# A change to a kernel

A Trainium2 kernel in raw Bass. Each change is traced through the code before it is run; then its result is given, and at the end why.

## The inputs

From the reference program:

~~~python
D_MODEL = 1024
BATCH = 1
SEQ = 512
DEPTH = 1
SB_HEADS = 8
SB_HEAD_DIM = 64
SB_WIDTH = SB_HEADS * SB_HEAD_DIM
SB_BLOCK = 128
POOL_WINDOWS = (2, 4, 8, 16)
POOL_GROUPS = 4
POOL_GROUP_DIM = 64
POOL_WIDTH = POOL_GROUPS * POOL_GROUP_DIM
GM_GROUPS = 4
GM_GROUP_DIM = 64
GM_WIDTH = GM_GROUPS * GM_GROUP_DIM
GM_CHUNK = 128
N_BRANCH = 3
D_FF = 4 * D_MODEL
RMS_EPS = 1e-6
IN_SIZES = (SB_WIDTH, SB_WIDTH, SB_WIDTH, POOL_WIDTH, GM_WIDTH, GM_WIDTH, N_BRANCH * D_MODEL)
D_IN = sum(IN_SIZES)
IN_SPLITS = tuple(int(s) for s in np.cumsum(IN_SIZES)[:-1])
GRID_W = 64
CTX_LEN = 256
N_MOD = 6
DIFF_HEADS = 4
DIFF_DH = 64
DIFF_VD = 2 * DIFF_DH
ATTN_WIDTH = DIFF_HEADS * DIFF_VD
HY_WIDTH = D_MODEL - ATTN_WIDTH
HY_ORDER = 2
HY_DIRS = 2
HY_EMB_DIM = 33
HY_BANDS = (HY_EMB_DIM - 1) // 2
HY_FILTER_ORDER = 64
HY_DECAY_TARGET = 1e-2
HY_FAST_DECAY_PCT = 0.3
HY_SLOW_DECAY_PCT = 1.5
Q_COLS = DIFF_HEADS * 2 * DIFF_DH
K_COLS = Q_COLS
V_COLS = ATTN_WIDTH
D_FF_2 = 2816
def setup_inputs(seed=0):
    out = dict(first_inputs(seed))
    for name, value in second_inputs(seed + 1).items():
        if name != "x":
            out[name + "_2"] = value
    return out
def setup_inputs(seed=0):
    import zlib
    import numpy as np
    out = dict(_drawn_inputs(seed))
    spreads = {}
    factors = {'gm_gain': 4.725,
     'b_spatial': 3.06,
     'ctx_2': 5.292,
     'c_ctx_2': 3.176,
     'b_mod_2': 7.126,
     'norm_mix_2': 8.0,
     'norm_ffn_2': 8.0,
     'lam_q1_2': 64.0,
     'lam_k1_2': 8.0,
     'lam_q2_2': 23.056,
     'lam_k2_2': 8.0,
     'subln_2': 40.313,
     'hy_conv_b_2': 43.025,
     'hy_b1_2': 3.642,
     'hy_b2_2': 2.741,
     'hy_freq_2': 8.0,
     'hy_norm_2': 39.978,
     'ffn_conv_b_2': 44.365,
     'final_norm_2': 2.799}
    for name, (base, spread) in spreads.items():
        noise = np.random.default_rng([zlib.crc32(name.encode()), seed]).standard_normal(out[name].shape)
        drawn = base * np.exp(spread * noise) if base else spread * noise
        out[name] = __import__('jax').numpy.asarray(drawn.astype(out[name].dtype))
    for name, factor in factors.items():
        out[name] = (out[name] * factor).astype(out[name].dtype)
    return out
~~~

## The kernel

This version passes the check below. Parts that the changes do not touch are left out, as marked.

~~~python
import numpy as np
import concourse.bass as bass
from concourse import mybir
from concourse.alu_op_type import AluOpType as ALU
from contextlib import ExitStack
F32 = mybir.dt.float32
F32R = mybir.dt.float32r
ACT = mybir.ActivationFunctionType
P = 128
S = 512
D = 1024
CHUNK = 2048
# ... lines 13 to 144 left out
class Waits:
    def __init__(self, engine, signal):
        self.engine, self.find, self.past = engine, signal, {}
    def wait_ge(self, name, n):
        s, before = self.find(name)
# ... lines 150 to 156 stand in the diff
          "rt": (("n1", 4), ("gm", 1), ("no", 4), ("nc", 1), ("nf", 4), ("n5", 1), ("n4", 4), ("nl", 4)),
          "rx": (("n2", 4), ("n3", 4)),
          "xn": (("n1", 4), ("n2", 4), ("nc", 2), ("n3", 4), ("n5", 4), ("n4", 4)),
          "hi": (("n1", 8), ("n2", 8), ("nc", 2), ("n3", 8), ("n5", 4), ("n4", 16)),
          "lo": (("n1", 8), ("n2", 8), ("n3", 6), ("n5", 4), ("n4", 12)),
# ... lines 162 to 164 left out
BEFORE_IT = {f"{n}_{kind}": (kind, sum(k for _, k in names[:i]))
             for kind, names in SHARED.items() for i, (n, _) in enumerate(names)}
CHAINS = {"p_turn": (("p_n1", 8), ("p_n2", 8), ("p_nc", 4), ("p_n3", 8), ("p_n5", 4), ("p_n4", 8)),
# ... lines 168 to 170 left out
          "p_score": (("p_sc", 24), ("p_ds", 16)),
          "p_weight": (("p_lk", 24), ("p_dt", 16)),
# ... lines 173 to 179 stand in the diff
          "v_side": (("f_red", 21), ("tap_mul", 16), ("pg_pool", 4), ("gm_nv", 4), ("mx_z", 2)),
          "v_gate": (("eg_raw", 6), ("eg_mul", 4), ("ef_v", 8), ("g_mul", 18)),
# ... lines 182 to 184 left out
          "v_narrow": (("ff_sq", 32), ("uc_v", 154), ("fin_y", 3)),
# ... lines 186 to 192 stand in the diff
          "a_narrow": (("ff_relu", 32), ("up_a", 22), ("fin_a", 1)),
# ... lines 194 to 216 left out
def program(nc, a):
    ctx = ExitStack()
    with ctx:
        base = (nc.sbuf_base + 63) // 64 * 64
        names, sems, BANK = {}, {}, {}
        def at(name, kb, shape, dt=F32):
            names[name] = names.get(name, 0) + 1
            return nc.alloc_sbuf_tensor_at(f"{name}_{names[name]}", shape, dt, offset=base + int(kb * 1024))
# ... lines 225 to 229 left out
        def sem(name):
            return signal(name)[0]
# ... lines 232 to 235 left out
        WT = [at("wt", 3 * i, [P, 6, P]) for i in range(2)]
# ... lines 237 to 247 left out
        CT, ZC = at("ct", 184, [P, 2, D]), at("zc", 40, [P, 8, 256])
# ... lines 249 to 262 stand in the diff
        XN3, XN4 = at("xn3", 168, [P, 4, S]), at("xn4", 96, [P, 4, D])
# ... lines 264 to 269 left out
        CST = at("cst", 200, [P, 4, P])
# ... lines 271 to 274 left out
        SMT = at("small", 206.125, [P, 160])
        SRT = at("smallring", 206.75, [P, 128])
        WPT = at("wpool", 207.25, [P, 2, 64])
        RD = at("rd", 207.25, [P, 32])
        PS = ctx.enter_context(nc.psum_tensor("PS", [P, 8, S], F32))
        IDENT, ONES = (CST[:, i, :] for i in range(2))
# ... lines 281 to 283 left out
        MOD, MODC, SILU = SMT[:, 0:48], SMT[:, 48:64], SMT[:, 64:80]
        AX, AC, AFF = SMT[:, 80:88], SMT[:, 88:96], SMT[:, 96:104]
        LAM, SUBG, LR, SUBR = SMT[:, 104:105], SMT[:, 105:106], SMT[:, 106:110], SMT[:, 110:158]
        N1, NG, NO, N2 = SRT[:, 0:16], SRT[:, 16:32], SRT[:, 32:56], SRT[:, 56:72]
        NF, N3, NC = SRT[:, 72:96], SRT[:, 0:16], SRT[:, 16:24]
        ND = [SRT[:, 96 + 8 * i:104 + 8 * i] for i in range(4)]
# ... lines 290 to 294 left out
        def f32(x):
            return x.bitcast(F32)
# ... lines 297 to 299 left out
        R0 = RD[:, :].rearrange("p (n m) -> p m n", m=2)[:, 0, :]
# ... lines 301 to 311 left out
        DIFF = [(h, qb) for h in range(4) for qb in range(4)]
# ... lines 313 to 349 left out
        def tensor_program(engine):
# ... lines 351 to 356 left out
            def bank(key, s, n, among=None):
                among = among or turns[0]
                i = place.get(among, -1) + 1
                place[among] = i
                b = among[i % len(among)]
                if drained[b] is not None:
                    e.wait_ge(drained[b][0], drained[b][1])
                drained[b] = (s, n)
                BANK[key] = b
                return b
            def mm(out, l, r, start, stop):
                return nc.tensor.matmul(out, l, r, start=start, stop=stop, skip_group_check=True)
# ... lines 369 to 376 left out
            def tp(out, in_):
                return nc.tensor.transpose(out, in_, IDENT)
# ... lines 379 to 501 left out
            def second(k):
                if k < 3:
                    filter_layer(k)
                elif k < 11:
                    taps(*divmod(k - 3, 2))
                elif k >= 16:
                    mix(k - 16)
# ... lines 509 to 760 left out
            def diff_scores(n):
                h, qb = DIFF[n]
# ... lines 763 to 766 left out
                for x, c, w in ((0, 0, 512), (1, 512, 256)):
                    for i, (qt, kt) in enumerate(((QTh, KTh), (QTh, KTl), (QTl, KTh))):
                        for m in range(2):
                            pr = slice(64 * m, 64 * m + 64)
                            r = mm(PS[:, 2 * m + x, 0:w], qt[pr, h, qb * P:(qb + 1) * P], kt[pr, h, c:c + w], i == 0, i == 2)
                r.then_inc(sem("p_ds"), 1)
            def diff_turn(n):
# ... lines 774 to 776 left out
                for k in range(6):
                    i = tp(flat[:, k * P:(k + 1) * P], EM[n % 2][0][:, k * P:(k + 1) * P])
                i.then_inc(sem("p_dt"), 1)
            def diff_values(n):
                h, _ = DIFF[n]
                BANK["dv", n] = b = TPAIR[0] + 1
                e.wait_ge("v2_ev", 3)
                e.wait_ge("v2_evv", 3)
# ... lines 785 to 791 stand in the diff
                    bank(("hy", j), "hc_v", 6 * j + 6, RING2)
# ... lines 793 to 796 left out
            RING4, ACC = (0, 1, 2, 3), (4, 5, 6, 7)
            ACC_TURN = ((6, 7, 4, 5), (7, 5, 4, 6))
            def hyena_group(j):
                bank(("hy", j), "hc_v", 6 * j + 6, ACC if j == 10 else RING4)
# ... lines 801 to 803 left out
            def hyena_turn(j):
                b = bank(("ht", j), "u_ev", j + 1, ACC if j == 9 else RING4)
                e.wait_ge("hc_v", 6 * j + 6)
# ... lines 807 to 823 stand in the diff
                else:
# ... lines 825 to 828 left out
                if n < len(DIFF):
# ... lines 830 to 834 left out
                if n:
                    diff_values(n - 1)
            hyena_turn(7)
            def forward(o, f):
                n = 4 * o + f
                for c in range(2):
                    b = bank(("fw", n, c), "pr_v", 6 * n + 4, RING4)
# ... lines 842 to 846 left out
            def backward(o, f):
                n = 4 * o + f
                y = n % 3
                for c in range(2):
                    e.wait_ge("ys_lo", 2 * n + c + 1)
                    for q in range(2):
                        if f == 0:
                            a = 2 * c + q
                            bank(("acc", o, a), *(("ac_q", 2 * o + a - 1) if a > 1 else ("ac_v", 4 * o + 2 * a + 2)),
# ... lines 856 to 858 left out
                i.then_inc(sem("p_bw"), 1)
# ... lines 860 to 871 stand in the diff
                        backward(o, f - 2)
# ... lines 873 to 880 left out
                hyena_turn(8 + 3 * o)
# ... lines 882 to 888 stand in the diff
                    e.wait_ge(*O_READY(c))
# ... lines 890 to 895 left out
            O2, O3 = (O2h, O2l), (O3h, O3l)
            banks0 = [bank(("o2", i), "o2_v", i + 1, RING4) for i in range(4)]
            wide2(0, banks0, [(O2, c) for c in range(4)])
            turn("n5", 4, XN3, "n5_xn", split_out("n5"), "p_n5", ACC)
            wide2(0, banks0, [(O3, c) for c in range(4, 8)])
            def turn_n4(hf, tiles):
                for k in KT:
                    if k % 2 == 0 and tiles[0] == 2 * hf:
                        bank(("n4", hf, k // 2), *Z_HALF(k + 1, hf), RING4 if hf == 0 else tuple(BANK["o2", 4 + i] for i in range(4)))
                    for i in tiles:
                        e.wait_ge("n4_xn", i + 1)
                        c = 256 * (k % 2) + P * (i % 2)
                        m = tp(PS[:, BANK["n4", hf, k // 2], c:c + P], XN4[:, i, k * P:(k + 1) * P])
                    if k % 2 and tiles[-1] == 2 * hf + 1:
                        m.then_inc(sem("p_n4"), 1)
            rows(1, "o2", "o2_v", lambda i: 4 + i + 1, "w_out_2", KT, lambda c: tile(*(O2 if c < 4 else O3), c % 4), "p_o2",
                 among=tuple(BANK["n5", k] for k in range(4)), between=lambda i, j: turn_n4(0, (0, 1)) if (i, j) == (3, 1) else None)
# ... lines 913 to 951 left out
        def scalar_program(engine):
# ... lines 953 to 965 left out
            def tables(name):
                nc.scalar.preload_act_table_set(name)
# ... lines 968 to 981 left out
                act(HTh[:, k, :], PS[:, BANK["n1", k], :], ACT.Copy, scale=pp("g_mix_pre", k)).then_inc(sem("n1_hi"), 1)
# ... lines 983 to 986 left out
            def first(k):
                if k < 4:
                    weights(unit("w_in", 0, 1536 + k * P) + SLOTS - 1)
                    e.wait_ge("p_proj", k + 1)
                    ps = PS[:, BANK["proj", k], :]
# ... lines 992 to 1007 left out
                        **({"scale": 0.125} if j < 4 else {})).then_inc(sem("qk_hi"), 1)
# ... lines 1009 to 1012 left out
            def second(k):
                if k < 3:
                    e.wait_ge("f_red", 7 * k + 7)
                    act(T((4, 5, 4)[k]), T(3), ACT.Sin).then_inc(sem("f_sin"), 1)
                elif k < 11:
                    i, o = divmod(k - 3, 2)
                    if o == 0:
                        e.wait_ge("d_w4", 48)
                        if i:
                            e.wait_ge("tap_mul", 4 * i)
                        act(DEC[:, :], DELT[:, :], ACT.Exp, scale=pp("negt", i)).then_inc(sem("dec"), 1)
                elif k == 13:
                    e.wait_ge("tap_ed", 16)
                    for i in range(4):
                        act(TMP[:, 3 + 2 * (i % 2), 256 * (i // 2):256 * (i // 2) + 256], GV[:, i, :], ACT.Square,
                            accum_out=NG[:, i:i + 1]).then_inc(sem("gm_sq"), 1)
                    root(NG[:, 8:12], NG[:, 0:4], 256, "gm_sq", 4).then_inc(sem("gm_rt"), 1)
                elif k == 14:
                    tables("natural_log_exp_and_others")
                    e.wait_ge("d_f", 80)
                    act(NEG[:, :, :], CST[:, 2:4, :], ACT.Copy).then_inc(sem("neg"), 1)
                elif k >= 16:
                    q = k - 16
                    if q < 2:
                        e.wait_ge("p_mix", q + 1)
                        act(OTh[:, 4 + q, :], PS[:, BANK["mix", q], :], ACT.Copy,
                            scale=pp("pool_scale", q)).then_inc(sem("mx_hi"), 1)
                    else:
                        e.wait_ge("mx_gu", q - 1)
                        act(OTh[:, 4 + q, :], T(3 + 2 * (q - 2)), ACT.Copy).then_inc(sem("mx_hi"), 1)
# ... lines 1043 to 1124 left out
            def square_out(i, n):
# ... lines 1126 to 1128 left out
                act(T(q % 6), PS[:, BANK["out", q], :], ACT.Square,
                    accum_out=NO[:, 2 * i + n:2 * i + n + 1]).then_inc(sem("o_sq"), 1)
# ... lines 1131 to 1159 left out
            for hf in range(2):
# ... lines 1161 to 1180 left out
                def square_fo(i, n):
# ... lines 1182 to 1184 left out
                    act(T(q % 2), half(Y, i, n), ACT.Square,
                        accum_out=NF[:, 2 * i + n:2 * i + n + 1]).then_inc(sem("nf_sq"), 1)
# ... lines 1187 to 1193 left out
            for k in KT:
# ... lines 1195 to 1197 left out
                act(ZC[:, k, :], PS[:, BANK["nc", k // 2], k % 2 * 256:k % 2 * 256 + 256], ACT.Identity,
                    scale=AC[:, k:k + 1], bias=MODC[:, k:k + 1]).then_inc(sem("nc_za"), 1)
# ... lines 1200 to 1207 left out
            for i in range(4):
# ... lines 1209 to 1213 left out
                act(Y[:, i, :], X[:, i, :], ACT.Square, accum_out=N3[:, i:i + 1]).then_inc(sem("n3_sq"), 1)
# ... lines 1215 to 1218 left out
            def shifted(key, kd, w, slots, gain, shift, dh):
                def close(k):
                    e.wait_ge(key + ("_za" if k % 2 else "_zv"), k // 2 + 1)
                    act(dh[:, k, :], T(slots[k % len(slots)], w), ACT.Copy).then_inc(sem(key + "_hi"), 1)
# ... lines 1223 to 1237 left out
            def rope(key, r):
# ... lines 1239 to 1242 left out
                act(T(2 + r % 3), PS[:, BANK[key], :], ACT.Copy).then_inc(sem("rp_cp"), 1)
            def rotated(r):
                e.wait_ge("rp_add", 2 * r + 2)
                dh = QTh[:, r, :] if r < 4 else KTh[:, r - 4, 256:]
                act(dh, T(2 + r % 3), ACT.Copy, **({"scale": 0.125} if r < 4 else {})).then_inc(sem("qk2_hi"), 1)
# ... lines 1248 to 1259 left out
            for m in range(4):
                weights(unit("w_in_2", 0, S + m * P) + SLOTS - 1)
                e.wait_ge("p_kc", m + 1)
                act(KTh[:, m, 0:256], PS[:, BANK["kc", m], :256], ACT.Copy).then_inc(sem("kc_hi"), 1)
# ... lines 1264 to 1269 left out
            for i in V2_TURN:
                if i % 2:
                    continue
                e.wait_ge("p_v2", V2_TURN.index(i) + 1)
# ... lines 1274 to 1288 stand in the diff
                e.wait_ge("p_dv", n - 1)
                b = BANK["dt", n]
                flat = PS[:, b:b + 2, :].rearrange("p a n -> p (a n)")[:, 0:768]
                act(WT[n % 2][:, :, :], flat.rearrange("p (k q) -> p k q", k=6), ACT.Copy).then_inc(sem("wt_ev"), 1)
            def diff_scores(n, m):
# ... lines 1294 to 1297 left out
                act(EM[n % 2][m][:, :], s, ACT.Exp, bias=ND[n % 4][:, m:m + 1],
                    accum_out=ND[n % 4][:, 2 + m:3 + m]).then_inc(sem("df_e"), 1)
            def conv_center(j):
# ... lines 1301 to 1304 left out
                act(T(HSLOT(j)), PS[:, BANK["hy", j], :], ACT.Identity, scale=pp("hy_conv_w_2", 12 + j),
                    bias=pp("hy_conv_b_2", j)).then_inc(sem("hc_a"), 1)
            def hyena_turn(j):
                e.wait_ge("p_ht", j + 1)
                act(U[:, :, j * P:(j + 1) * P], PS[:, BANK["ht", j], :].rearrange("p (i c) -> p i c", i=4),
                    ACT.Copy).then_inc(sem("u_ev"), 1)
            def fold(o, cs):
                e.wait_ge("p_dv", 16)
                for c in cs:
                    e.wait_ge("fd_v", 4 * o + c + 1)
# ... lines 1315 to 1321 stand in the diff
                if n:
                    diff_turn(n - 1)
# ... lines 1324 to 1331 stand in the diff
                        weights(unit("w_in_2", 0, 1536 + n // 2 * P) + SLOTS - 1)
                else:
                    fold(0, (0, 1))
                    hyena_turn(TURN_AT[1][0])
# ... lines 1336 to 1352 stand in the diff
                    e.wait_ge("pr_v", 6 * n + 5 + c)
                    if n >= 3:
                        e.wait_ge("p_bw", n - 2)
                    act(YS[n % 3][0][:, c, :], T(2 + 2 * (n % 2) + c), ACT.Copy).then_inc(sem("ys_hi"), 1)
            for o in range(2):
                for f in range(4):
                    weights(unit("dft_f", 128, f * P, o) + SLOTS - 1)
                    spectral(4 * o + f)
                    if f == 0 and o == 0:
# ... lines 1362 to 1375 stand in the diff
                        weights(unit("dft_i", 0, 0, o) + SLOTS - 1 if f == 2 else unit("dft_i", P, 0, o) + SLOTS - 1)
# ... lines 1377 to 1382 left out
                for i in range(2):
                    e.wait_ge("p_bw", 4 * o + 4)
                    act(T(2 + 3 * i), PS[:, BANK["acc", o, 2 + i], :], ACT.Copy).then_inc(sem("ac_q"), 1)
                if o == 0:
                    fold(1, range(4))
                    weights(unit("w_in_2", 0, 1536 + 9 * P) + SLOTS - 1)
# ... lines 1389 to 1395 stand in the diff
            engine.dma_start(X[:, :, :], a["xs"].rearrange("(t p) d -> p t d", p=P)).then_inc(sem("d_xb"), 16)
            for i in range(4):
                e.wait_ge(*Z_READY(1, i))
                act(XN3[:, i, :], U[:, i, 0:512], ACT.Square, accum_out=N5[:, i:i + 1]).then_inc(sem("n5_sq"), 1)
            root(N5[:, 8:12], N5[:, 0:4], 512, "n5_sq", 4).then_inc(sem("n5_rt"), 1)
            weights(unit("w_out_2", 3 * P, 0) + SLOTS - 1)
            for k in range(4):
                e.wait_ge("p_n5", k + 1)
                act(O3h[:, k, :], PS[:, BANK["n5", k], :], ACT.Copy, scale=pp("hy_norm_2", k)).then_inc(sem("n5_hi"), 1)
            def square_o2(i, n):
                q = 4 * n + i
                e.wait_ge(*X_READY("o2", q))
                e.wait_ge("o2_sq", q - 3)
                act(XN3[:, q % 4, :], half(X, i, n), ACT.Square,
                    accum_out=N4[:, 2 * i + n:2 * i + n + 1]).then_inc(sem("o2_sq"), 1)
            def shifted_half(hf, middle=None):
                c = HALF(hf)
                def close(k):
                    e.wait_ge(*Z_HALF(k, hf))
                    act(HTh[:, k, c], T(4 + k % 4)[:, c], ACT.Copy).then_inc(sem("n4_hi"), 1)
                for k in KT:
                    if k % 4 > 1:
# ... lines 1418 to 1420 left out
                        act(T(4 + k % 4)[:, c], PS[:, BANK["n4", hf, k // 2], HALF(k % 2)], ACT.Identity,
                            scale=AFF[:, k:k + 1], bias=MOD[:, 24 + k:25 + k]).then_inc(sem("n4_za"), 1)
# ... lines 1423 to 1440 left out
            for first_m, count in ((0, 12), (12, 10)):
                for m in range(first_m, first_m + count):
# ... lines 1443 to 1453 left out
                    act(FFh[:, m - first_m, :], z, ACT.Copy).then_inc(sem("ug_hi"), 1)
                if first_m:
                    tables("sqrt_and_others")
                for n in range(2):
                    weights(unit("ffn_w_down_2", (first_m + count - 1) * P, n * S) + SLOTS - 1)
                    for i in range(4 if first_m else 0):
                        q = 4 * n + i
                        if q == 7:
                            for c, s in ((0, 7), (1, 12)):
                                cols = slice(256 * c, 256 * c + 256)
                                e.wait_ge("dn_xv", 2 + c)
                                act(T(3)[:, cols], half(X, 3, 1)[:, cols], ACT.Square,
                                    accum_out=NL[:, s:s + 1]).then_inc(sem("dn_sq"), 1)
# ... lines 1467 to 1474 left out
                        act(T(q % 4), half(X, i, n), ACT.Square,
                            accum_out=NL[:, 2 * i + n:2 * i + n + 1]).then_inc(sem("dn_sq"), 1)
                        if n:
                            root(NL[:, 16 + i:17 + i], NL[:, 8 + i:9 + i], D, "nl_v", 2 * i + 1).then_inc(sem("nl_rt"), 1)
        def vector_program(engine):
            e = Waits(engine, signal)
            tt, ts, stt = nc.vector.tensor_tensor, nc.vector.tensor_scalar, nc.vector.scalar_tensor_tensor
            low, summed = [0], [0]
            def modulation(i, h):
# ... lines 1484 to 1488 left out
                if m < 8:
# ... lines 1490 to 1493 left out
                    stt(TMP[:, 6:8, :].rearrange("p a n -> p (a n)"), r, 1.0, BC[0][:, :], ALU.mult, ALU.mult,
                        accum_out=MODC[:, c:c + 1]).then_inc(sem("mod_acc"), 1)
# ... lines 1496 to 1537 left out
            def filter_layer(l):
                ps, y, n = PS[:, BANK["filt", l], :], T(3), T((4, 5, 4)[l])
# ... lines 1540 to 1565 left out
            def mix(q):
                if q < 2:
                    e.wait_ge("mx_hi", q + 1)
                    stt(OTl[:, 4 + q, :], PS[:, BANK["mix", q], :], pp("pool_scale", q), f32(OTh[:, 4 + q, :]), ALU.mult,
                        ALU.subtract).then_inc(sem("mx_lo"), 1)
# ... lines 1571 to 1573 left out
                if q == 3:
                    for j in range(2):
                        e.wait_ge("mx_hi", j + 3)
                        tt(OTl[:, 6 + j, :], T(3 + 2 * j), f32(OTh[:, 6 + j, :]), ALU.subtract).then_inc(sem("mx_lo"), 1)
            def second(k):
                if k < 3:
                    filter_layer(k)
                elif k < 11:
                    taps(*divmod(k - 3, 2))
                elif k == 12:
                    for i, (pr, j, src) in enumerate(POOLED):
                        e.wait_ge("pg", 13 + i)
                        stt(PT[pr, j, :], src[pr, j, :], pp("invw", j)[pr, :], PT[pr, j, :], ALU.mult,
                            ALU.subtract).then_inc(sem("pg_pool"), 1)
                elif k >= 13:
                    if k == 13:
                        e.wait_ge("gm_rt", 1)
                        nc.vector.reciprocal(NG[:, 12:16], NG[:, 8:12]).then_inc(sem("gm_r"), 1)
                        e.wait_ge("gm_r", 1)
                        e.wait_ge("d_g", 112)
                        for i in range(4):
                            stt(GV[:, i, :], GV[:, i, :], NG[:, 12 + i:13 + i], GMG, ALU.mult,
                                ALU.mult).then_inc(sem("gm_nv"), 1)
                    if k >= 16:
                        mix(k - 16)
            def scores(n):
# ... lines 1600 to 1603 left out
                stt(x, z, 0.0, x, ALU.max, ALU.add).then_inc(sem("sb_sp"), 1)
# ... lines 1605 to 1609 left out
                tt(SPL[h % 2][:, o], x, f32(SPH[h % 2][:, o]), ALU.subtract).then_inc(sem("sb_pl"), 1)
            def values(p):
                h, ss = SB[2 * p]
                if ss[-1] == 0:
                    e.wait_ge("ot_hi", h // 2 + 1)
                    tt(OTl[:, h // 2, :], PS[:, BANK["o", h // 2], :], f32(OTh[:, h // 2, :]),
                       ALU.subtract).then_inc(sem("ot_lo"), 1)
            def early(f):
# ... lines 1618 to 1620 left out
                if part == 3:
                    e.wait_ge("p_eg", g + 1)
                    if g == 5:
                        e.wait_ge("d_tap7", 64)
# ... lines 1625 to 1634 stand in the diff
                if p == 1:
                    for f in EARLY_FIRST:
# ... lines 1637 to 1650 left out
            for m in range(EARLY):
# ... lines 1652 to 1659 left out
                for j, (to, of) in enumerate(TURNED):
                    e.wait_ge("ef_hi", 2 * m + j + 1)
                    tt(MTl[:, m, to], g0[:, of], f32(MTh[:, m, to]), ALU.subtract).then_inc(sem("ef_v"), 1)
            for m in range(EARLY, 8):
# ... lines 1664 to 1672 left out
                for j, (to, of) in enumerate(TURNED):
                    e.wait_ge("g_hi", 2 * q + j + 1)
                    tt(MTl[:, m, to], T(3 * (q % 2))[:, of], f32(MTh[:, m, to]), ALU.subtract).then_inc(sem("g_lo"), 1)
            def total(r, i, s, sq):
                e.wait_ge(sq, 4 + i + 1)
# ... lines 1678 to 1686 left out
            def scaled(key, r, i):
# ... lines 1688 to 1690 left out
                ts(Y[:, i, :], X[:, i, :], r[:, 12 + i:13 + i], None, ALU.mult).then_inc(sem(key + "_xn"), 1)
# ... lines 1692 to 1819 left out
            def rotated(r):
# ... lines 1821 to 1830 left out
                if r < 4:
                    stt(dl, T(2 + r % 3), 0.125, f32(dh), ALU.mult, ALU.subtract).then_inc(sem("qk2_lo"), 1)
                else:
                    tt(dl, T(2 + r % 3), f32(dh), ALU.subtract).then_inc(sem("qk2_lo"), 1)
# ... lines 1835 to 1840 left out
            for m in range(4):
                weights(unit("w_in_2", 0, S + m * P) + SLOTS - 1)
                e.wait_ge("kc_hi", m + 1)
                tt(KTl[:, m, 0:256], PS[:, BANK["kc", m], :256], f32(KTh[:, m, 0:256]), ALU.subtract).then_inc(sem("kc_lo"), 1)
# ... lines 1845 to 1849 left out
            for i in V2_TURN:
# ... lines 1851 to 1853 left out
                ts(V2[:, i, :], PS[:, BANK["v2", i], :], 2.0 ** -10, None, ALU.mult).then_inc(sem("v2_evv"), 1)
# ... lines 1855 to 1857 left out
            tt(lp, lt[:, 0:2, :], lt[:, 2:4, :], ALU.mult).then_inc(sem("lam_v"), 1)
            e.wait_ge("lam_v", 1)
            nc.vector.reduce_sum(LR[:, 0:2], lp, axis=mybir.AxisListType.X).then_inc(sem("lam_v"), 1)
            lam_init = 0.8 - 0.6
            e.wait_ge("lam_e", 1)
            ts(LR[:, 2:4], LR[:, 2:4], 2.0 ** 118, None, ALU.min).then_inc(sem("lam_v"), 1)
            e.wait_ge("lam_v", 3)
            tt(LAM, LR[:, 3:4], LR[:, 2:3], ALU.subtract).then_inc(sem("lam_v"), 1)
            e.wait_ge("lam_v", 4)
            ts(LAM, LAM, lam_init, None, ALU.subtract).then_inc(sem("lam_v"), 1)
            ts(SUBG, pp("subln_2"), 1.0 - lam_init, None, ALU.mult).then_inc(sem("lam_v"), 1)
            def fold(o, cs):
                for c in cs:
# ... lines 1871 to 1878 left out
                    tt(T(2 + c), U[:, i, 0:512], U[:, i + 2, 0:512], ALU.add if c < 2 else ALU.subtract).then_inc(sem("fd_v"), 1)
            def fold_low(o, c):
                e.wait_ge("ed_hi", 4 * o + c + 1)
# ... lines 1882 to 1890 stand in the diff
                for m in range(2):
                    s = PS[:, 2 * m:2 * m + 2, :].rearrange("p a n -> p (a n)")[:, 0:768]
                    nc.vector.reduce_max(r[:, m:m + 1], s, axis=mybir.AxisListType.X, negate=True).then_inc(sem("df_mx"), 1)
            def diff_weights(n):
# ... lines 1895 to 1899 left out
                e.wait_ge("lam_v", 5)
                ts(r[:, 4:5], r[:, 2:3], q[:, 1:2], LAM, ALU.mult, ALU.mult).then_inc(sem("df_r"), 1)
                e.wait_ge("df_r", 2 * n + 2)
                stt(e0, e1, r[:, 4:5], e0, ALU.mult, ALU.add).then_inc(sem("df_w"), 1)
            def hyena_conv(j, steps=range(6)):
                out, ps = T(HSLOT(j)), PS[:, BANK["hy", j], :]
                e.wait_ge("hc_a", j + 1)
                for i in steps:
                    w, do, di = CONV[i]
                    e.wait_ge("hc_v", 6 * j + i)
                    stt(out[:, do], ps[:, di], pp("hy_conv_w_2", 12 * w + j), out[:, do], ALU.mult,
                        ALU.add).then_inc(sem("hc_v"), 1)
            for n in range(len(DIFF) + 1):
                if n < len(DIFF):
                    diff_max(n)
                if n > 1:
                    if n < len(DIFF):
# ... lines 1917 to 1922 left out
                if n < len(DIFF):
                    diff_weights(n)
# ... lines 1925 to 1935 stand in the diff
                k0, k2 = 2 + 2 * (n % 2), 3 + 2 * (n % 2)
# ... lines 1937 to 1944 left out
                tt(T(k0), T(k0), T(6), ALU.subtract).then_inc(sem("pr_v"), 1)
# ... lines 1946 to 1964 stand in the diff
                for f in range(4):
                    weights(unit("dft_f", 128, f * P, o) + SLOTS - 1)
# ... lines 1967 to 1977 stand in the diff
                    acc = PS[:, BANK["acc", o, i], :]
                    for k, t, op in ((3 + 3 * i, i, ALU.add), (4 + 3 * i, i + 2, ALU.subtract)):
# ... lines 1980 to 1985 left out
                if o == 0:
# ... lines 1987 to 1993 stand in the diff
                ts(XN3[:, i, :], U[:, i, 0:512], N5[:, 12 + i:13 + i], None, ALU.mult).then_inc(sem("n5_xn"), 1)
            weights(unit("w_out_2", 3 * P, 0) + SLOTS - 1)
            for k in range(4):
                e.wait_ge("n5_hi", k + 1)
                stt(O3l[:, k, :], PS[:, BANK["n5", k], :], pp("hy_norm_2", k), f32(O3h[:, k, :]), ALU.mult,
                    ALU.subtract).then_inc(sem("n5_lo"), 1)
            def out_2(i, n):
# ... lines 2001 to 2004 left out
                if q >= 4:
                    e.wait_ge(*X_READY("o2", q - 4))
                tt(T(q % 4), PS[:, BANK["o2", q], :], BC[1][:, n * S:(n + 1) * S], ALU.mult).then_inc(sem("o2_v"), 1)
# ... lines 2008 to 2011 left out
            def shifted_half(hf):
                c = HALF(hf)
                def close(k):
# ... lines 2015 to 2017 left out
                    tt(HTl[:, k, c], T(4 + k % 4)[:, c], f32(HTh[:, k, c]), ALU.subtract).then_inc(sem("n4_lo"), 1)
# ... lines 2019 to 2030 left out
            def scaled_n4(i):
                factor(N4, i, "n4_v", "n4_rt")
                ts(XN4[:, i, :], X[:, i, :], N4[:, 20 + i:21 + i], None, ALU.mult).then_inc(sem("n4_xn"), 1)
# ... lines 2034 to 2058 left out
                    tt(z[:, cols], PS[:, BANK[("dn", 12), 7 + c], 0:256], BC[0][:, wide], ALU.mult).then_inc(sem("dn_v"), 1)
# ... lines 2060 to 2073 left out
            for first_m, count in ((0, 12), (12, 10)):
                for m in range(first_m, first_m + count):
                    z, ps = T(m % 4), PS[:, BANK["up", m, 0], :]
# ... lines 2077 to 2109 left out
        def gpsimd_program(engine):
# ... lines 2111 to 2220 left out
            for q in range(32):
                e.wait_ge("ff_hi", q + 1)
                tt(FFl[:, q % 16, :], T(2 + q % 2), f32(FFh[:, q % 16, :]), ALU.subtract).then_inc(sem("ff_lo"), 1)
# ... lines 2224 to 2229 left out
            for i in range(0, 8, 4):
                e.wait_ge("nc_hi", i // 4 + 1)
                tt(HCl[:, i:i + 4, :], ZC[:, i:i + 4, :], f32(HCh[:, i:i + 4, :]), ALU.subtract).then_inc(sem("nc_lp"), 1)
            e.wait_ge("n3_xn", 4)
            weights(unit((1, 1, 3), 0, 0))
            for k in (1, 5):
                e.wait_ge("n3_hi", k + 1)
                tt(HTl[:, k, :], T((5, 6, 7, 4)[k % 4]), f32(HTh[:, k, :]), ALU.subtract).then_inc(sem("n3_lp"), 1)
# ... lines 2238 to 2248 left out
            def fold(o):
# ... lines 2250 to 2258 stand in the diff
            for o in range(2):
                for f in range(4):
                    n = 4 * o + f
                    weights(unit("dft_f", 128, f * P, o) + SLOTS - 1)
                    for c in range(2):
# ... lines 2264 to 2273 stand in the diff
                e.wait_ge("ac_v", 4 * o + 2)
                e.wait_ge("u_ev", 8 if o == 0 else 12)
                tt(U[:, 2, 0:512], T(4), U[:, 2, (o + 1) * S:(o + 2) * S], ALU.mult).then_inc(sem("z_p"), 1)
                if o == 0:
# ... lines 2278 to 2284 stand in the diff
                e.wait_ge("o2_v", q + 1)
                e.wait_ge("d_xb", 16)
                tt(x, x, T(q % 4), ALU.add).then_inc(sem("o2_xp"), 1)
            for hf in range(2):
                for k in (1, 5):
                    c = HALF(hf)
                    e.wait_ge("n4_hi", 8 * hf + k + 1)
                    tt(HTl[:, k, c], T(5)[:, c], f32(HTh[:, k, c]), ALU.subtract).then_inc(sem("n4_lp"), 1)
                    weights(unit("ffn_w_up_2", 0, 0))
            for first_m, count in ((0, 12), (12, 10)):
                for m in range(first_m, first_m + count):
                    e.wait_ge("ug_hi", m + 1)
                    tt(FFl[:, m - first_m, :], T(m % 4), f32(FFh[:, m - first_m, :]), ALU.subtract).then_inc(sem("ug_lo"), 1)
# ... lines 2298 to 2452 left out
def constants():
# ... lines 2454 to 2462 left out
    nf = 16
# ... lines 2464 to 2498 left out
    at = np.arange(256)
# ... lines 2500 to 2526 left out
        at = 0
# ... lines 2528 to 2569 left out
~~~

## The check

Each version is built for the chip and then run in the instruction-level simulator with its race detector on. The run must end, and the outputs must be finite and agree with the reference within bounds. A version can fail by a data race, a semaphore race, a deadlock, NaN or inf, wrong values, a read of memory that it has not written, or a refusal by the build. The simulator fills memory that was never written with NaN and refuses most reads of bytes that still belong to an earlier tile.

## Change 1, to the kernel above

~~~diff
--- before.py
+++ after.py
@@ -150,7 +150,7 @@
         if n > 0 and self.past.get(s.name, 0) < before + n:
             self.past[s.name] = before + n
             self.engine.wait_ge(s, before + n)
-SHARED = {"sq": (("n1", 4), ("gm", 4), ("o", 8), ("nc", 2), ("nf", 8), ("s2", 4), ("n5", 4), ("o2", 8), ("dn", 9)),
+SHARED = {"sq": (("n1", 4), ("gm", 4), ("o", 8), ("nc", 2), ("nf", 8), ("s2", 16), ("n5", 4), ("o2", 8), ("dn", 9)),
           "sx": (("n2", 4), ("n3", 4)),
           "r": (("n1", 4), ("gm", 1), ("n2", 4), ("nc", 1), ("n3", 4), ("n5", 1)),
           "v": tuple((n, 8) for n in ("no", "nf", "n4", "nl")),
@@ -173,7 +173,7 @@
           "p_value": (("p_val", 24), ("p_dv", 16)),
           "p_narrow": (("p_ff", 32), ("p_up", 44)),
           "p_wide": (("p_o", 8), ("p_fo", 16), ("p_o2", 8), ("p_dn", 17)),
-          "p_subn": (("p_sub", 1), ("p_sn", 4)),
+          "p_subn": (("p_sn", 4),),
           "high": (("qk_hi", 8), ("mx_hi", 4), ("ot_hi", 4), ("ef_hi", 4), ("g_hi", 12), ("ff_hi", 32), ("qk2_hi", 8),
                    ("ys_hi", 16), ("ug_hi", 22)),
           "low": (("qk_lo", 8), ("mx_lo", 4), ("ot_lo", 4), ("g_lo", 12), ("qk2_lo", 8)),
@@ -186,7 +186,7 @@
           "v_wide": (("o_y", 8), ("fo_y", 16), ("o2_v", 8), ("dn_v", 17)),
           "v_x": (("x2", 4), ("x1", 4), ("fin", 4)),
           "v_add": (("o2_xv", 2), ("dn_xv", 3)),
-          "v_sub": (("sub_v", 7), ("sn_v", 4)),
+          "v_sub": (("sub_v", 7), ("o2_lo", 4)),
           "a_first": (("proj_ev", 4), ("gmv_ev", 4), ("v_ev", 4), ("fo_c", 8)),
           "a_sig": (("eg_sig", 6), ("g_sig", 18)),
           "a_filt": (("f_sin", 3), ("dec", 4)),
@@ -249,14 +249,13 @@
         HCh, HCl = at("HCh", 136, [P, 8, 256], F32R), at("HCl", 128, [P, 8, 256], F32R)
         KTh, KTl = at("KTh", 96, [P, 4, 768], F32R), at("KTl", 108, [P, 4, 768], F32R)
         QTh, QTl = at("QTh", 120, [P, 4, S], F32R), at("QTl", 144, [P, 4, S], F32R)
-        O2h, O2l = at("O2h", 136, [P, 4, S], F32R), at("O2l", 144, [P, 4, S], F32R)
-        O2F, S2F = at("o2f", 136, [P, 4, S]), at("s2f", 128, [P, 4, S])
+        O2h, O2l = at("O2h", 128, [P, 4, S], F32R), at("O2l", 144, [P, 4, S], F32R)
+        XO, SQO = at("xo", 136, [P, 4, S]), at("sqo", 128, [P, P])
         V2 = at("V2", 152, [P, 6, S])
         CS = at("cs", 152, [P, 2, S])
         EM = [[at("em", 164 + 3 * (2 * i + j), [P, 768]) for j in range(2)] for i in range(2)]
         U = at("U", 96, [P, 4, 1536])
         KF = [at("kf", 120 + 4 * i, [P, 2, S]) for i in range(2)]
-        NDG, NO2 = at("ndg", 132, [P, S]), at("no2", 134, [P, S])
         EDh, EDl = at("EDh", 152, [P, 4, S], F32R), at("EDl", 160, [P, 4, S], F32R)
         YS = [(at("ysh", k, [P, 2, S], F32R), at("ysl", k + 4, [P, 2, S], F32R)) for k in (0, 8, 168)]
         O3h, O3l = at("O3h", 152, [P, 4, S], F32R), at("O3l", 160, [P, 4, S], F32R)
@@ -785,7 +784,7 @@
                 e.wait_ge("wt_ev", n + 1)
                 drained[b] = ("dv_ev", n + 1)
                 for k in range(6):
-                    i = mm(PS[:, b, 256:384], V2[:, k, h * P:(h + 1) * P], WT[n % 2][:, k, :], k == 0, k == 5)
+                    i = mm(PS[:, b, 256:384], WT[n % 2][:, k, :], V2[:, k, h * P:(h + 1) * P], k == 0, k == 5)
                 i.then_inc(sem("p_dv"), 1)
             def hyena_part(j, part):
                 if part == 0:
@@ -807,17 +806,12 @@
                 for i in range(4):
                     r = tp(PS[:, b, i * P:(i + 1) * P], T(HSLOT(j))[:, i * P:(i + 1) * P])
                 r.then_inc(sem("p_ht"), 1)
-            def sub_sums():
-                b = bank("sub", "sub_v", 1, ACC)
-                e.wait_ge("s2_sq", 4)
-                for h in range(4):
-                    for i in range(4):
-                        r = mm(PS[:, b, 4 * h + i:4 * h + i + 1], S2F[:, h, i * P:(i + 1) * P], ONES[:, 0:1], True, True)
-                r.then_inc(sem("p_sub"), 1)
-            def sub_scale(h):
-                b = bank(("sn", h), "sn_v", h + 1, RING4 if h == 1 else ACC)
-                e.wait_ge("sn_dg", 4 * h + 4)
-                mm(PS[:, b, :], ONES, NDG[:, :], True, True).then_inc(sem("p_sn"), 1)
+            def sub_turn(h):
+                b = bank(("sn", h), "o2_lo", h + 1, RING4 if h == 1 else ACC)
+                e.wait_ge("sn_x", 4 * h + 4)
+                for i in range(4):
+                    r = tp(PS[:, b, i * P:(i + 1) * P], XO[:, i, h * P:(h + 1) * P])
+                r.then_inc(sem("p_sn"), 1)
             for n in range(len(DIFF) + 1):
                 if n < len(DIFF):
                     diff_scores(n)
@@ -860,12 +854,10 @@
             for o in range(2):
                 for f in range(4):
                     forward(o, f)
-                    if f == 0 and o == 0:
-                        sub_sums()
                     if f == 1 - o:
-                        sub_scale(3 * o)
+                        sub_turn(3 * o)
                     if f == 3 and o == 0:
-                        sub_scale(1)
+                        sub_turn(1)
                     if f == 1 and o:
                         hyena_turn(9)
                     if f >= 2 and o == 0:
@@ -882,7 +874,7 @@
                 if o == 0:
                     hyena_group(9)
                     hyena_group(10)
-                    sub_scale(2)
+                    sub_turn(2)
             def wide2(n, banks, parts):
                 for j, (x, c) in enumerate(parts):
                     wk = weights("w_out_2", c * P, n * S)
@@ -1274,15 +1266,11 @@
                 act(V2[:, i, :], PS[:, BANK["v2", i], :], ACT.Copy, scale=2.0 ** -10).then_inc(sem("v2_ev"), 1)
             e.wait_ge("lam_v", 2)
             act(LR[:, 2:4], LR[:, 0:2], ACT.Exp).then_inc(sem("lam_e"), 1)
-            def diff_values(n):
+            def diff_squares(n):
                 h, qb = DIFF[n]
-                e.wait_ge("p_dv", n + 1)
-                e.wait_ge("lam_v", 6)
-                act(O2F[:, h, qb * P:(qb + 1) * P], PS[:, BANK["dv", n], 256:384], ACT.Copy,
-                    scale=SUBG).then_inc(sem("dv_o"), 1)
-            def diff_squares(h):
-                e.wait_ge("dv_ev", 4 * h + 4)
-                act(S2F[:, h, :], S2F[:, h, :], ACT.Square, scale=2.0 ** -4).then_inc(sem("s2_sq"), 1)
+                e.wait_ge("dv_ev", n + 1)
+                act(SQO[:, :], XO[:, qb, h * P:(h + 1) * P], ACT.Square, scale=2.0 ** -4,
+                    accum_out=SUBR[:, n:n + 1]).then_inc(sem("s2_sq"), 1)
             def diff_turn(n):
                 e.wait_ge("p_dt", n + 1)
                 e.wait_ge("d_xs", 16)
@@ -1315,7 +1303,7 @@
                     act(EDh[:, c, :], T(2 + c), ACT.Copy).then_inc(sem("ed_hi"), 1)
             for n in range(len(DIFF) + 1):
                 if n > 1:
-                    diff_values(n - 2)
+                    diff_squares(n - 2)
                 if n == len(DIFF):
                     for j in TURN_AT[0]:
                         hyena_turn(j)
@@ -1324,8 +1312,6 @@
                 if n < len(DIFF):
                     diff_scores(n, 0)
                     diff_scores(n, 1)
-                    if n > 1 and n % 4 == 1:
-                        diff_squares((n - 5) // 4)
                     if n % 2:
                         conv_center(n // 2)
                     else:
@@ -1336,17 +1322,17 @@
                     fold(0, (2, 3))
                     for j in TURN_AT[1][1:]:
                         hyena_turn(j)
-            diff_values(len(DIFF) - 1)
-            def sub_diag(h):
+            diff_squares(len(DIFF) - 1)
+            tables("sqrt_and_others")
+            def sub_scaled(h):
                 e.wait_ge("sub_v", 7)
-                e.wait_ge("p_sn", h)
                 for i in range(4):
-                    act(NDG[:, i * P:(i + 1) * P], IDENT, ACT.Copy,
-                        scale=SUBR[:, 32 + 4 * h + i:33 + 4 * h + i]).then_inc(sem("sn_dg"), 1)
+                    x = XO[:, i, h * P:(h + 1) * P]
+                    act(x, x, ACT.Copy, scale=SUBR[:, 32 + 4 * h + i:33 + 4 * h + i]).then_inc(sem("sn_x"), 1)
             def sub_high(h):
-                e.wait_ge("sn_v", h + 1)
-                act(O2h[:, h, :], NO2[:, :], ACT.Copy).then_inc(sem("o2_hi"), 1)
-            diff_squares(3)
+                e.wait_ge("p_sn", h + 1)
+                e.wait_ge("lam_v", 6)
+                act(O2h[:, h, :], PS[:, BANK["sn", h], :], ACT.Copy, scale=SUBG).then_inc(sem("o2_hi"), 1)
             hyena_turn(7)
             def spectral(n):
                 for c in range(2):
@@ -1362,14 +1348,14 @@
                         e.wait_ge("sub_v", 4)
                         act(SUBR[:, 16:32], SUBR[:, 16:32], ACT.Sqrt, scale=2.0 ** -8,
                             bias=1e-6 * 2.0 ** -8).then_inc(sem("sub_rt"), 1)
-                        sub_diag(0)
+                        sub_scaled(0)
                     if f == 1:
                         sub_high(3 * o)
                         if o == 0:
-                            sub_diag(1)
+                            sub_scaled(1)
                     if f == 3 and o == 0:
                         sub_high(1)
-                        sub_diag(2)
+                        sub_scaled(2)
                     if f == 1 and o:
                         hyena_turn(9)
                     if f >= 2:
@@ -1389,7 +1375,7 @@
                     conv_center(9)
                     weights(unit("w_in_2", 0, 1536 + 10 * P) + SLOTS - 1)
                     sub_high(2)
-                    sub_diag(3)
+                    sub_scaled(3)
                     conv_center(10)
             e.wait_ge("p_bw", 8)
             e.wait_ge("d_xs", 16)
@@ -1625,10 +1611,10 @@
                     nc.vector.tensor_copy(EG[g], PS[:, BANK["eg", g], :]).then_inc(sem("eg_raw"), 1)
             for k in range(20):
                 first(k)
-                second(k)
                 if k == 18:
                     for i in range(2):
                         scores(i)
+                second(k)
             for i in range(2, 4):
                 scores(i)
             for p in range(PAIRS + 1):
@@ -1882,9 +1868,8 @@
                 tt(EDl[:, c, :], T(2 + c), f32(EDh[:, c, :]), ALU.subtract).then_inc(sem("ed_lo"), 1)
             def diff_values(n):
                 h, qb = DIFF[n]
-                e.wait_ge("dv_o", n + 1)
-                ts(S2F[:, h, qb * P:(qb + 1) * P], PS[:, BANK["dv", n], 256:384], 2.0 ** 64, -2.0 ** 64, ALU.min,
-                   ALU.max).then_inc(sem("dv_ev"), 1)
+                e.wait_ge("p_dv", n + 1)
+                nc.vector.tensor_copy(XO[:, qb, h * P:(h + 1) * P], PS[:, BANK["dv", n], 256:384]).then_inc(sem("dv_ev"), 1)
             def diff_max(n):
                 r = ND[n % 4]
                 e.wait_ge("p_ds", n + 1)
@@ -1925,11 +1910,10 @@
                     weights(unit("w_in_2", 0, 1536 + n // 2 * P) + SLOTS - 1)
                 if n:
                     diff_values(n - 1)
-            def sub_high(h):
-                e.wait_ge("p_sn", h + 1)
-                e.wait_ge("dv_o", 4 * h + 4)
-                e.wait_ge("o2_lo", h)
-                tt(NO2[:, :], O2F[:, h, :], PS[:, BANK["sn", h], :], ALU.mult).then_inc(sem("sn_v"), 1)
+            def sub_low(h):
+                e.wait_ge("o2_hi", h + 1)
+                stt(O2l[:, h, :], PS[:, BANK["sn", h], :], SUBG, f32(O2h[:, h, :]), ALU.mult,
+                    ALU.subtract).then_inc(sem("o2_lo"), 1)
             def spectral(n):
                 kf = KF[n % 2]
                 br, bi = PS[:, BANK["fw", n, 0], :], PS[:, BANK["fw", n, 1], :]
@@ -1946,19 +1930,19 @@
                 e.wait_ge("pr_v", 6 * n + 4)
                 tt(T(k2), T(k2), T(7), ALU.add).then_inc(sem("pr_v"), 1)
             spectral(0)
-            ps, fits, r, q = PS[:, BANK["sub"], 0:16], SUBR[:, 0:16], SUBR[:, 16:32], SUBR[:, 32:48]
-            e.wait_ge("p_sub", 1)
-            tt(q, ps, R0, ALU.mult).then_inc(sem("sub_v"), 1)
+            sums, r, q = SUBR[:, 0:16], SUBR[:, 16:32], SUBR[:, 32:48]
+            e.wait_ge("s2_sq", 16)
+            tt(q, sums, R0, ALU.mult).then_inc(sem("sub_v"), 1)
             e.wait_ge("sub_v", 1)
             tt(q, q, R0, ALU.mult).then_inc(sem("sub_v"), 1)
             e.wait_ge("sub_v", 2)
-            ts(fits, q, 2.0 ** 100, 0.0625, ALU.is_lt, ALU.mult).then_inc(sem("sub_v"), 1)
+            ts(sums, q, 2.0 ** 100, 0.0625, ALU.is_lt, ALU.mult).then_inc(sem("sub_v"), 1)
             ts(r, q, 2.0 ** 100, 2.0 ** 21, ALU.min, ALU.mult).then_inc(sem("sub_v"), 1)
             e.wait_ge("sub_v", 4)
             e.wait_ge("sub_rt", 1)
             nc.vector.reciprocal(q, r).then_inc(sem("sub_v"), 1)
             e.wait_ge("sub_v", 5)
-            tt(q, q, fits, ALU.mult).then_inc(sem("sub_v"), 1)
+            tt(q, q, sums, ALU.mult).then_inc(sem("sub_v"), 1)
             e.wait_ge("sub_v", 6)
             stt(q, q, 1024.0, R0, ALU.mult, ALU.mult).then_inc(sem("sub_v"), 1)
             for o in range(2):
@@ -1967,11 +1951,11 @@
                     if f or o:
                         spectral(4 * o + f)
                     if f == 1:
-                        sub_high(3 * o)
+                        sub_low(3 * o)
                     if f == 1 and o:
                         hyena_conv(10)
                     if f == 3 and o == 0:
-                        sub_high(1)
+                        sub_low(1)
                 hyena_conv(8 + 3 * o)
                 e.wait_ge("p_bw", 4 * o + 4)
                 for i in range(2):
@@ -1987,7 +1971,7 @@
                     for c in (0, 2):
                         fold(1, (c, c + 1))
                         fold_low(1, c)
-                    sub_high(2)
+                    sub_low(2)
                     hyena_conv(9)
             factor_of(N5, 4, "n5_r", "n5_rt")
             for i in range(4):
@@ -2250,9 +2234,6 @@
                 for c in (1, 3):
                     e.wait_ge("ed_hi", 4 * o + c + 1)
                     tt(EDl[:, c, :], T(2 + c), f32(EDh[:, c, :]), ALU.subtract).then_inc(sem("ed_lp"), 1)
-            def sub_low(h):
-                e.wait_ge("o2_hi", h + 1)
-                tt(O2l[:, h, :], NO2[:, :], f32(O2h[:, h, :]), ALU.subtract).then_inc(sem("o2_lo"), 1)
             weights(PRE[1])
             fold(0)
             weights(PRE[2])
@@ -2264,10 +2245,6 @@
                         e.wait_ge("ys_hi", 2 * n + c + 1)
                         tt(YS[n % 3][1][:, c, :], T(2 + 2 * (n % 2) + c), f32(YS[n % 3][0][:, c, :]),
                            ALU.subtract).then_inc(sem("ys_lo"), 1)
-                    if f == 1:
-                        sub_low(3 * o)
-                    if n == 3:
-                        sub_low(1)
                     if f >= 2:
                         weights(unit("dft_i", 0, 0, o) + SLOTS - 1 if f == 2 else unit("dft_i", P, 0, o) + SLOTS - 1)
                 weights(unit("dft_i", 3 * P, 0, o) + SLOTS - 1)
@@ -2278,7 +2255,6 @@
                     fold(1)
                     weights(unit("w_in_2", 0, 1536 + 9 * P) + SLOTS - 1)
                     weights(unit("w_in_2", 0, 1536 + 10 * P) + SLOTS - 1)
-                    sub_low(2)
             weights(unit("w_out_2", 3 * P, 0) + SLOTS - 1)
             for q in range(6):
                 x = half(X, q % 4, q // 4)
~~~

### Trace

1. Hunks in order.
 - SHARED `s2` goes from 4 to 16.
 - Chain `p_subn` keeps only `p_sn` 4.
 - Chain `v_sub` replaces `sn_v` by `o2_lo` 4.
 - Buffers: O2h moves from 136 to 128, XO (136) and SQO (128) are new; O2F, S2F, NDG and NO2 go.
 - PE: the value matmul swaps its operands; `sub_sums` goes; `sub_turn` transposes XO.
 - ACT: `diff_squares(n)` uses `accum_out`; `sub_scaled` works in place; `sub_high` reads PSUM; a sqrt table preload is added.
 - VectorE: scores(0), scores(1) move ahead of second(18); `dv_ev` is a plain copy; the sums come from SUBR; `sub_low` moves here.
 - GpSimd: `sub_low` and its three calls go.

2. Counts. The bases before s2 sum to 4+4+8+2+8 = 26. The loop calls `diff_squares(n-2)` for n=2..16, giving 0..14, and the trailing call gives 15: sixteen increments. `s2_sq` 16 therefore asks for 42, and n5 starts at 42. `sub_v` still increments seven times, all before the first `sub_low`, so `o2_lo` h+1 is 7+h+1 on one VectorE counter. `p_sn` has four turns.

3. Matmul. `mm(PS[:, b, 256:384], WT[n % 2][:, k, :], V2[:, k, h * P:(h + 1) * P]...)` contracts keys and gives [query, vd], 128 by 128. Both operands are F32 in SBUF. XO[:, qb, h*P..] receives it. `sub_turn` transposes XO[:, i, h*P..] to columns i*P, so PS is [vd, 512 queries], which is what O2h[:, h, :] holds. SUBG is per vd partition and is now applied after the turn. The query scale SUBR[:, 32+4h+i] is per partition before the turn. Both axes agree.

4. Sums. `accum_out=SUBR[:, n:n + 1]` with n=4h+qb adds over vd, matching R0's index n and its query partition. Does losing the 2^64 clamp alter values? By the arithmetic alone, if the sum becomes inf, q is inf, `is_lt` gives 0, the min gives a finite r, and q ends at 0, as with the clamp; the check can still fail such a run for the inf itself. A q below 2^100 with R0 at least about 1/768 needs a sum below about 2^120, which is finite. XO is finite unless LAM near its 2^118 limit meets very large values. An inf in SUBR remains possible for extreme lambda inputs.

5. Buffers. XO is 4*512*4 = 8 KiB, 136 to 144; O2h takes 128 to 136; O2l begins at 144, so they meet without overlap. HCh and HCl lie under XO and O2h. XO's first write waits `p_dv` 1, which follows the context matmuls on PE. SQO shares O2h's first 512 bytes. `sub_high(0)` waits `p_sn` 1, behind `sn_x` 4, behind `sub_v` 7, behind `s2_sq` 16, so the last square is done. KF ends at 128 and XN4 at 112.

6. Is SQO rewritten by ACT with nothing between? Square n-2 is followed by `diff_turn(n-1)`, whose `wt_ev` n leads to `p_dv` n, then `dv_ev` n, which the next square awaits. The last one awaits `dv_ev` 16, behind `wt_ev` 16. ScalarE is strict FIFO in the Trainium skill's page on PSUM, so each rewrite follows the earlier one.

7. In-place scaling: `sub_scaled` waits `sub_v` 7, past all sixteen squares that read XO. `sn_x` 4h+4 gates each turn. `sub_low(h)` waits `o2_hi` h+1, so ACT and VectorE never read the sn bank together, a case the Trainium skill's page on PSUM calls a collision. The next PE use waits `o2_lo`. SUBG is covered by `lam_v` 6 on ACT and then `o2_hi`.

8. Bank rotation. Dropping `sub` shifts the ACC ring: sn0 takes 4, hyena 10 takes 5, sn2 takes 6, sn3 takes 7, hyena turn 9 takes 4.
 - For o=0 the accumulators take 6,7,4,5; bank 4 waits `o2_lo` 1, issued on VectorE at f=1 and met before PE's backward at f=2.
 - Hyena 10 on bank 5 waits `ac_q` 2, which ACT issues after `p_bw` 4.
 - sn2 waits `ac_v` 2 and sn3 waits `ac_v` 4, both after `p_bw` 4.
 - Turn 9 waits `ac_q` 1.
 - For o=1, order 7,5,4,6 waits `o2_lo` 4, `hc_v` 66, `u_ev` 10 and `o2_lo` 3. All of these are produced by f=1 work whose PE inputs (sn3, forward(1,1), turn 9) precede.
 
 No cycle shows. The n5 banks become 5,6,7,4, and later users take them through BANK.

9. Cross-engine order at f=0: VectorE finishes spectral(0), waits `s2_sq` 16, reaches `sub_v` 4; ACT takes the square root; VectorE reaches 7; ACT scales; PE turns at f=1. At the end of o=0, `sub_turn(2)` needs `sn_x` 12 from ACT at f=3; `sub_scaled(3)` follows `sub_high(2)` and feeds PE's turn in the next pass. This closes.

10. Score reordering. Old VectorE ran mix(2), then scores 0 and 1; the new order reverses that. ACT at k=18 waits `mx_gu` 1, and `mx_z` in mix(2) plausibly feeds it. VectorE's scores use an x that probably comes from ACT. If ACT ran second(18) before its own score work, both would stall; if ACT's score work stands first, they would not. ACT's loop, the waits in `scores` and the `mx_gu` producer are left out, so this place stays open.

11. GpSimd lost only `sub_low`. NO2 has no reader left, and the removed `sn_v`, `dv_o` and `sn_dg` waits go with their blocks. The preload of `sqrt_and_others` comes after the last Exp of the loop; Copy and Square are used across sets in this kernel.

12. Weighing: shapes, counts, banks and reuse of bytes all close on printed lines. The riskiest new access is SQO under O2h, closed by `e.wait_ge("s2_sq", 16)` through `sub_v` and `sn_x`. The remaining risk is a deadlock from the moved scores, which no printed line proves. The forecast is a pass.

Verdict before the run: it passes the check (chance of passing: 73 in 100).

### Result

The version passed the check. It also gave the right result on a Trainium2 chip.

## Why change 1 passed

A near version failed with a data race:

~~~text
RaceCondition: Single-core race (core 0)
READ(smallring_1_133) without proper synchronization with prior op WRITE(smallring_1_133) which is Activation instruction #668, but this READ is only synchronized with Activation instructions through #666.
Prior Instruction I-9336 : ACT Activation wait:S[s_z_v]>=4 out=[dt.float32@xn3_1_118_set:[[2048, 128], [1, 512]], dt.float32@smallring_1_133_set+72:[[128, 128], [1, 1]]] in=[dt.float32@U_1_105_set:[[6144, 128], [1, 512]], 0, 1, 0] func=ActivationFunctionType.Square  update:S[s_sq]++1
[cut]
~~~

From that version to this one:

~~~diff
--- before.py
+++ after.py
@@ -151,5 +151,5 @@
             self.past[s.name] = before + n
             self.engine.wait_ge(s, before + n)
-SHARED = {"sq": (("n1", 4), ("gm", 4), ("o", 8), ("nc", 2), ("nf", 8), ("s2", 4), ("n5", 4), ("o2", 8), ("dn", 9)),
+SHARED = {"sq": (("n1", 4), ("gm", 4), ("o", 8), ("nc", 2), ("nf", 8), ("s2", 16), ("n5", 4), ("o2", 8), ("dn", 9)),
           "sx": (("n2", 4), ("n3", 4)),
           "r": (("n1", 4), ("gm", 1), ("n2", 4), ("nc", 1), ("n3", 4), ("n5", 1)),
~~~

The easiest place to break is the count of squares on the shared `sq` semaphore. `diff_squares(n)` now increments `s2_sq` once per block: n-2 = 0 to 14 in the loop and 15 after it, sixteen in all. `Waits.wait_ge` adds the sum of all earlier entries in `SHARED`, so the entry must say 16. With `("s2", 16)` the base of `s2` is 4+4+8+2+8 = 26 and that of `n5` is 42; `root(N5[:, 8:12], N5[:, 0:4], 512, "n5_sq", 4)` asks for 46, reached only after all four `n5` squares.

The near version kept `("s2", 4)`. Its `n5` base was 30, so the same wait asked for 34, a value that the sixteen squares (up to 42) had already passed. `s2_sq` 16 itself still meant 42, because only later entries shift. The message fits: the unprotected write is a `Square` from `U_1_105_set` with width 512, waiting on `s_z_v`, that writes `smallring_1_133_set+72` and updates `s_sq`. That is the first `n5` square. The reader is cut off; likely it is the `n5` root on ScalarE.

The rule is the code's own: an entry's count must equal the increments made under that name if later entries follow it. The race is the message's.

The trace in hindsight. The forecast was right. Step 2 decided it: sixteen increments, `s2_sq` 16 at 42, and `n5` starting at 42. It did not follow that base to the `n5` root, the wait which the near version broke, and step 12 ranked `SQO` under `O2h` as the riskiest access instead. One clause of step 8 is false on the printed lines: of the waits that the second pass's accumulators take, `o2_lo` 3 comes from `sub_low(2)`, which VectorE issues at the end of the first pass and not as work of f=1; it is produced earlier still, so the conclusion that no cycle shows is unharmed. Step 10 rested on left-out lines ("plausibly feeds it", "probably comes from ACT"); the pass settles that the moved `scores` do not deadlock in this program. Step 4's doubt about extreme lambda inputs was not run.

To carry over. When a change alters how often a semaphore shared by several phases is incremented, recount the increments against the table entry and recompute the first wait of the next phase, because the phase's own final wait can stay correct while every later one passes too early.
